# A change to a kernel

A Trainium2 kernel in raw Bass. Each change is traced through the code before it is run; then its result is given, and at the end why.

## The inputs

From the reference program:

~~~python
D_MODEL = 1024
BATCH = 1
SEQ = 256
DEPTH = 2
GRID_W = 64
HEAD_DIM = 64
EPS = 1e-6
ROPE_THETA = 10000.0
Q_BLOCK = 128
NEG_INF = -1e30
NA_HEADS = 4
NA_WIN_ROWS = 8
NA_WIN_COLS = 16
GQA_Q_HEADS = 6
GQA_KV_HEADS = 2
DIL_GROUPS = ((128, 1), (512, 4), (2048, 16))
DIL_HEADS_PER_GROUP = 2
DIL_HEADS = len(DIL_GROUPS) * DIL_HEADS_PER_GROUP
QA_W = NA_HEADS * HEAD_DIM
QB_W = GQA_Q_HEADS * HEAD_DIM
QC_W = DIL_HEADS * HEAD_DIM
KA_W = NA_HEADS * HEAD_DIM
KB_W = GQA_KV_HEADS * HEAD_DIM
KC_W = DIL_HEADS * HEAD_DIM
Q_W = QA_W + QB_W + QC_W
KV_W = KA_W + KB_W + KC_W
N_BRANCHES = 3
GATE_W = N_BRANCHES * D_MODEL
IN_W = Q_W + 2 * KV_W + GATE_W
BR_A = NA_HEADS * HEAD_DIM
BR_B = GQA_Q_HEADS * HEAD_DIM
BR_C = DIL_HEADS_PER_GROUP * HEAD_DIM
BRANCH_W = BR_A + BR_B + BR_C
FFN_DIM = 2816
N_EXPERTS = 8
TOP_K = 2
EXPERT_DIM = 3584
kernel_name = 'hybrid_gated_mixer_encoder'
_drawn_inputs = setup_inputs
def setup_inputs(seed: int = 0) -> dict:
    key = jax.random.key(seed)
    ks = jax.random.split(key, 12)
    n_dense = (DEPTH + 1) // 2
    n_moe = DEPTH // 2
    f32 = jnp.float32
    nrm = jax.random.normal
    x = nrm(ks[0], (BATCH, SEQ, D_MODEL), f32)
    norm_gains = 1.0 + 0.1 * nrm(ks[1], (DEPTH, 2, D_MODEL), f32)
    w_in = nrm(ks[2], (DEPTH, D_MODEL, IN_W), f32) * D_MODEL ** -0.5
    qk_gains = 1.0 + 0.1 * nrm(ks[3], (DEPTH, 3, 2, HEAD_DIM), f32)
    na_rpb = 0.1 * nrm(ks[4], (DEPTH, NA_HEADS, 2 * NA_WIN_ROWS - 1, 2 * NA_WIN_COLS - 1), f32)
    branch_scale = jnp.concatenate([
        jnp.full((BR_A,), BR_A ** -0.5, f32),
        jnp.full((BR_B,), BR_B ** -0.5, f32),
        jnp.full((BR_C,), BR_C ** -0.5, f32)])
    w_branch = nrm(ks[5], (DEPTH, BRANCH_W, D_MODEL), f32) * branch_scale[None, :, None]
    w_out = nrm(ks[6], (DEPTH, D_MODEL, D_MODEL), f32) * D_MODEL ** -0.5
    ffn_w_gu = nrm(ks[7], (n_dense, D_MODEL, 2 * FFN_DIM), f32) * D_MODEL ** -0.5
    ffn_w_down = nrm(ks[8], (n_dense, FFN_DIM, D_MODEL), f32) * FFN_DIM ** -0.5
    moe_router = nrm(ks[9], (n_moe, D_MODEL, N_EXPERTS), f32) * D_MODEL ** -0.5
    moe_w_gu = nrm(ks[10], (n_moe, N_EXPERTS, D_MODEL, 2 * EXPERT_DIM), f32) * D_MODEL ** -0.5
    moe_w_down = nrm(ks[11], (n_moe, N_EXPERTS, EXPERT_DIM, D_MODEL), f32) * EXPERT_DIM ** -0.5
    return {'x': x, 'norm_gains': norm_gains, 'w_in': w_in, 'qk_gains': qk_gains,
            'na_rpb': na_rpb, 'w_branch': w_branch, 'w_out': w_out,
            'ffn_w_gu': ffn_w_gu, 'ffn_w_down': ffn_w_down, 'moe_router': moe_router,
            'moe_w_gu': moe_w_gu, 'moe_w_down': moe_w_down}
def setup_inputs(seed=0):
    import zlib
    import numpy as np
    out = dict(_drawn_inputs(seed))
    spreads = {}
    factors = {}
    for name, (base, spread) in spreads.items():
        noise = np.random.default_rng([zlib.crc32(name.encode()), seed]).standard_normal(out[name].shape)
        drawn = base * np.exp(spread * noise) if base else spread * noise
        out[name] = __import__('jax').numpy.asarray(drawn.astype(out[name].dtype))
    for name, factor in factors.items():
        out[name] = (out[name] * factor).astype(out[name].dtype)
    return out
~~~

## The kernel

This version passes the check below. Parts that the changes do not touch are left out, as marked.

~~~python
from contextlib import ExitStack
import numpy as np
import concourse.bass as bass
from concourse import mybir
F32 = mybir.dt.float32
F32R = mybir.dt.float32r
I32 = mybir.dt.int32
ALU = mybir.AluOpType
ACT = mybir.ActivationFunctionType
AX_X = mybir.AxisListType.X
P = 128
SEQ, D_MODEL, DEPTH = 256, 1024, 2
BLOCKS = SEQ // P
DC = D_MODEL // P
# ... lines 15 to 18 left out
SCALE = HEAD ** -0.5
# ... lines 20 to 37 left out
EXPERTS, EXPERT_DIM = 8, 3584
SLOTS = 96
# ... lines 40 to 51 left out
TOKENS = 32
TOKEN_GROUPS = SLOTS // TOKENS
# ... lines 54 to 57 left out
STREAMS = 4
PARTS = 2
Y_STREAM = D_MODEL // STREAMS
STREAM = (COLS, EXPERT_DIM // STREAMS - COLS)
ACT_COL = (0, STREAM[0])
CHUNKS = [STREAMS * width // P for width in STREAM]
# ... lines 64 to 77 stand in the diff
C_ROPE = C_COLM + GRID_W
C_ZERO = C_ROPE + 2 * 2 * BLOCKS * HEAD
C_END = C_ZERO + D_MODEL
ROWS = SLOTS
NO_ROW = EXPERTS * ROWS
NO_Y = NO_ROW - ROWS
def softmax_units():
    v0 = 0
# ... lines 86 to 102 left out
DUOS = [(v, g) for v in range(NV) for g in range(len(UNITS[2 * v][0]))]
# ... lines 104 to 118 left out
    for layer in range(DEPTH):
        tiles += [("qkv", layer, n) for n in range(QKV_TILES)]
        tiles += [("gate", layer, n) for n in range(GATE_TILES)]
# ... lines 122 to 137 left out
DOWN = down_tiles()
# ... lines 139 to 142 left out
    for part in range(PARTS):
        for kind in "gu":
# ... lines 145 to 153 left out
def build(nc, x_in, norm_gains, w_in, qk_gains, na_rpb, w_branch, w_out, ffn_w_gu, ffn_w_down,
# ... lines 155 to 165 left out
    with ExitStack() as ctx:
        def sb(name, cols, dt=F32, scope=ctx):
            return scope.enter_context(nc.sbuf_tensor(name, [P, cols], dt))
# ... lines 169 to 172 left out
        def sem(name):
            return ctx.enter_context(nc.semaphore(name))
        bank = [ctx.enter_context(nc.psum_tensor(f"bank{i}", [P, 512], F32)) for i in range(8)]
# ... lines 176 to 178 left out
        (b_raw, b_hi), (b2_raw, b_lo) = sb_split("b", DC * SEQ), sb_split("b2", DC * SEQ)
        x_sb = sb("x_sb", BLOCKS * D_MODEL)
        h_sb = sb("h_sb", BLOCKS * D_MODEL)
        cst = sb("cst", C_BAND)
        qk_gain = sb("qk_gain", 6 * HEAD)
# ... lines 184 to 190 stand in the diff
        head_ss = sb("head_ss", BLOCKS * QK_HEADS)
        head_rstd = sb("head_rstd", BLOCKS * QK_HEADS)
        neg_max = sb("neg_max", NU * BLOCKS)
        exp_sum = sb("exp_sum", NU * BLOCKS)
# ... lines 195 to 214 left out
        late = sb("late", D_MODEL)
# ... lines 216 to 227 left out
        hT = [pair(a_hi, a_lo, DC * SEQ, SEQ), pair(b_hi, b_lo, DC * SEQ, SEQ)]
# ... lines 229 to 232 left out
        pickedT = a_raw[:, D_MODEL:D_MODEL + DC * SLOTS].rearrange("p (c t) -> p c t", t=SLOTS)
# ... lines 234 to 246 left out
        rope_a, rope_b = prob_area, probT_rope[:, 0:6 * SEQ]
        probT = probT_rope[:, 0:8 * SEQ].rearrange("p (s e c t) -> p s e c t", s=2, e=2, c=2)
# ... lines 249 to 255 stand in the diff
        esum = exp_sum[:, :].rearrange("p (u b) -> p u b", b=BLOCKS)
        rsum = exp_rsum[:, :].rearrange("p (u b) -> p u b", b=BLOCKS)
        ident = cst[:, C_IDENT:C_IDENT + P]
# ... lines 259 to 265 stand in the diff
        mod16 = attn_cst[:, C_MOD16 - C_BAND:C_COLM - C_BAND]
        colmask = attn_cst[:, C_COLM - C_BAND:C_ROPE - C_BAND]
        rope_cs = attn_cst[:, C_ROPE - C_BAND:C_ZERO - C_BAND].rearrange("p (r s b d) -> p r s b d", r=2, s=2, b=BLOCKS)
        ffn_act = [score_area[:, i * 512:(i + 1) * 512] for i in range(2)]
        at = [TOKEN_GROUPS * STREAM[0]]
# ... lines 271 to 283 stand in the diff
        row_at = rows_f[:, two * EXPERTS:(two + BLOCKS) * EXPERTS].rearrange("p (b e) -> p b e", b=BLOCKS)
        row_f = rows_f[:, (two + BLOCKS) * EXPERTS:]
        pairs = sorting[:, 0:EXPERTS * EXPERTS].rearrange("p (a b) -> p a b", b=EXPERTS)
        count, key, order, lowest, highest, position, cap, margin, is_last = [
# ... lines 288 to 291 left out
            "p (k b) -> p k b", k=2)
# ... lines 293 to 300 stand in the diff
        lo_ready = sem("lo_ready")
        w_used = sem("w_used")
        gainT_done, gainT_ready = sem("gainT_done"), sem("gainT_ready")
        sumsq_done, rstd_ready = sem("sumsq_done"), sem("rstd_ready")
        h_ready, xT_done = sem("h_ready"), sem("xT_done")
        hT_hi_ready, hT_ready = sem("hT_hi_ready"), sem("hT_ready")
# ... lines 307 to 318 left out
        sigmoid_done, y_done, y_read = sem("sigmoid_done"), sem("y_done"), sem("y_read")
# ... lines 320 to 330 stand in the diff
        rows_zeroed, ranks_ready, dispatched, picked_loaded = (
            sem("rows_zeroed"), sem("ranks_ready"), sem("dispatched"), sem("picked_loaded"))
# ... lines 333 to 338 left out
        expert_rank = sem("expert_rank")
# ... lines 340 to 419 left out
        def passes(eng, first_picks, body, next_round=None):
# ... lines 421 to 430 left out
            if OVER:
                eng.wait_ge(most_ready, 1)
                count = eng.value_load(most[0:1, 0:1], min_val=0, max_val=2 * SEQ)
# ... lines 434 to 439 left out
        def _(sp):
# ... lines 441 to 475 left out
            def load_tile(j, e):
# ... lines 477 to 484 left out
                part, first, n = DOWN[t]
# ... lines 486 to 535 left out
            if OVER:
                sp.wait_ge(most_ready, 1)
                count = sp.value_load(most[0:1, 0:1], min_val=0, max_val=2 * SEQ)
# ... lines 539 to 546 left out
        def _(pool):
            steps = [0]
            def own(ins):
                steps[0] += 1
                ins.then_inc(pool_step, 1)
                pool.wait_ge(pool_step, steps[0])
# ... lines 553 to 566 left out
            def norm_power(k):
                for b in range(BLOCKS):
# ... lines 569 to 571 left out
                    nc.gpsimd.tensor_tensor(rstd[:, b:b + 1], first, neg_half[:, 0:1], ALU.pow).then_inc(rstd_ready, 1)
            def head_power(layer, n):
# ... lines 574 to 577 left out
                half = neg_half[:, 0:BLOCKS * (hi - lo)].rearrange("p (b h) -> p b h", b=BLOCKS)
                nc.gpsimd.tensor_tensor(hr[:, :, lo:hi], v, half, ALU.pow).then_inc(head_rstd_ready, 1)
# ... lines 580 to 602 left out
            def bias_mask(layer):
                pool.wait_ge(bias_loaded, 16 * BLOCKS * 2 * NA_HEADS * (layer + 1))
                v = bias_sb[:, :].rearrange("p (n c) -> p n c", c=GRID_W)
                nc.gpsimd.tensor_tensor(v, v, colmask.unsqueeze(1).broadcast_to([P, v.shape[1], GRID_W]),
                                        ALU.add).then_inc(bias_ready, 1)
            for layer in range(DEPTH):
# ... lines 609 to 617 left out
                if layer + 1 < DEPTH:
                    pool.wait_ge(score_masked, MASKED * (layer + 1))
                    load_bias(layer + 1)
                norm_power(2 * layer + 1)
# ... lines 622 to 631 stand in the diff
            own(nc.gpsimd.tensor_scalar(row_at, position.unsqueeze(1).broadcast_to([P, BLOCKS, EXPERTS]),
                                        float(ROWS), None, ALU.mult))
            own(nc.gpsimd.tensor_tensor(row_at, row_at, ranks, ALU.add))
            own(nc.gpsimd.tensor_tensor(rank, ranks, cap.unsqueeze(1).broadcast_to([P, BLOCKS, EXPERTS]), ALU.subtract))
# ... lines 636 to 647 left out
            pool.wait_ge(h_scaled, BLOCKS)
# ... lines 649 to 654 left out
            pool.wait_ge(y_stored, Y_ZEROED + 16 * STREAMS * (EXPERTS - 1))
# ... lines 656 to 659 left out
        def _(act):
            gains_by_layer = qk_gains.rearrange("l a b d -> l (a b d)")
            split = Splitter(act, "hi")
            def norm_squares(k):
                for b in range(BLOCKS):
                    if k == 0:
                        act.wait_ge(x_loaded[b], 16)
                    for half in range(2):
                        if k:
                            act.wait_ge(x_ready, 4 * (k - 1) + 2 * b + half + 1)
                            act.wait_ge(rstd_ready, BLOCKS * k)
                        cols = slice(half * 512, (half + 1) * 512)
                        nc.scalar.activation(h[:, b, cols], x[:, b, cols], ACT.Square, scale=D_MODEL ** -0.5,
                                             accum_out=sumsq[:, 2 * b + half:2 * b + half + 1]).then_inc(sumsq_done, 1)
            def hT_hi(k):
                for c in range(DC):
                    if c < 4:
                        act.wait_ge(xT_done, 4 * k + c + 1)
                    else:
                        act.wait_ge(hT_ready, DC * k + c - 3)
# ... lines 680 to 708 left out
                last_tile = used(layer, "gate", p)
# ... lines 710 to 713 left out
            def exponents(layer, u):
                v, e = divmod(u, 2)
                act.wait_ge(max_ready, NU * layer + u + 1)
                for b in range(BLOCKS):
                    if UNITS[u][3] == "B":
                        src, scale = score_bank(DUOS.index((v, 0)), e)[:, b * SEQ:(b + 1) * SEQ], SCALE
                    else:
                        src, scale = soft(u)[:, b, :], 1.0
# ... lines 722 to 748 left out
            for layer in range(DEPTH):
# ... lines 750 to 798 left out
                split.dense(used(layer, "out", OUT_TILES - 1))
# ... lines 800 to 809 stand in the diff
                        gate_tile = used(layer // 2, "g", s)
                        split.dense(gate_tile + 2)
# ... lines 812 to 817 left out
                        if layer == 0 and s == 6:
                            act.dma_start(picked_rows[NO_ROW:NO_ROW + P, :], constants[:, C_ZERO:C_END]).then_inc(rows_zeroed, 16)
# ... lines 820 to 826 left out
                            act.wait_ge(ffn_act_ready, s - 1)
# ... lines 828 to 843 stand in the diff
                for part in range(PARTS):
                    act.wait_ge(w_used, moe_used(item, MOE_PLACE[("g", part, DC - 1)]))
                    for b in range(groups):
                        nc.scalar.activation(act_cols(b, part), bank[b][:, 0:STREAM[part]], ACT.Silu).then_inc(silu_done, 1)
# ... lines 848 to 850 left out
                if first:
                    act.wait_ge(y_stored, item * 16 * STREAMS + Y_ZEROED)
                for b in order:
# ... lines 854 to 858 left out
                    if not (first and more):
                        nc.scalar.copy(y_hi[:, cols], y_place(b)).then_inc(y_hi_ready, 1)
                    elif b == order[0]:
                        nc.scalar.copy(y_raw[:, cols], y_place(b)).then_inc(last_y_copied, 1)
                    elif b == order[1]:
                        nc.scalar.copy(y_raw[:, cols], y_place(b)).then_inc(y_copied, TOKEN_GROUPS + 1 - groups)
            passes(act, first_picks, expert)
        @block.vector
        def _(dve):
            steps = [0]
            def own(ins):
                steps[0] += 1
                ins.then_inc(dve_step, 1)
                dve.wait_ge(dve_step, steps[0])
            def norm_apply(k):
                for b in range(BLOCKS):
                    dve.wait_ge(rstd_ready, BLOCKS * k + b + 1)
# ... lines 876 to 879 left out
                if k == 0:
                    dve.wait_ge(gainT_done, 1)
                    nc.vector.tensor_copy(gainT[:, :], bank[0][:, 0:2 * DEPTH * DC]).then_inc(gainT_ready, 1)
                    dve.wait_ge(gainT_ready, 1)
                    split.dense(1)
                for c in range(DC):
# ... lines 886 to 889 left out
                    last.then_inc(hT_ready, 1)
# ... lines 891 to 991 left out
            def merge(layer, m):
# ... lines 993 to 998 left out
                if m >= 2:
                    dve.wait_ge(merged_ready, k - 1)
# ... lines 1001 to 1003 left out
                nc.vector.tensor_tensor(gate_yc[s], c[:, 0:SEQ], gatesT[:, 2 * DC + m, :], ALU.mult).then_inc(y_read, 1)
                dve.wait_ge(y_read, k + 1)
                own(nc.vector.tensor_tensor(gate_yab[s], gate_y[s][:, 0, :], gate_y[s][:, 1, :], ALU.add))
                nc.vector.tensor_tensor(gate_sum[s], gate_yab[s], gate_yc[s], ALU.add).then_inc(merged_sum, 1)
            def merged_lo_part(layer, m):
# ... lines 1009 to 1019 stand in the diff
                        dve.wait_ge(residual_done, 3 * k + i + 1)
# ... lines 1021 to 1023 left out
                    nc.vector.tensor_tensor(v, v, bank[i][:, :], ALU.add).then_inc(x_ready, 1)
            split = Splitter(dve, "lo")
            for layer in range(DEPTH):
# ... lines 1027 to 1051 left out
                for m in range(0, DC, 2):
# ... lines 1053 to 1056 left out
                    if not last:
                        split.dense(used(layer, "branch", m // 2) + 2)
                    merged_lo_part(layer, m)
                    merged_lo_part(layer, m + 1)
# ... lines 1061 to 1073 stand in the diff
                        if s >= 2:
                            dve.wait_ge(w_used, used(layer // 2, "d", s - 2))
                        hi, lo = [v[:, s % 2].rearrange("p j t -> p (j t)") for v in ffn_actT]
                        own(nc.vector.tensor_copy(hi, ffn_act[s % 2]))
                        nc.vector.tensor_tensor(lo, ffn_act[s % 2], hi, ALU.subtract).then_inc(ffn_act_ready, 1)
                    last_tile = used(layer // 2, "d", FFN_STEPS - 1)
                    split.dense(last_tile + 1)
                    add_residual(2 * layer + 1, last_tile)
# ... lines 1082 to 1126 stand in the diff
                own(nc.vector.tensor_tensor(pairs, key.unsqueeze(1).broadcast_to([P, EXPERTS, EXPERTS]),
                                            key.unsqueeze(2).broadcast_to([P, EXPERTS, EXPERTS]), ALU.is_lt))
                own(nc.vector.tensor_reduce(order, pairs, AX_X, ALU.add))
# ... lines 1130 to 1135 left out
                nc.vector.scalar_tensor_tensor(out=margin, in0=count, scalar=float(SLOTS), in1=cap,
                                               op0=ALU.add, op1=ALU.subtract).then_inc(position_ready, 1)
                dve.wait_ge(position_ready, 1)
                nc.vector.tensor_reduce(most[:, 0:1], margin, AX_X, ALU.max).then_inc(most_ready, 1)
                own(nc.vector.tensor_tensor(pairs, position.unsqueeze(1).broadcast_to([P, EXPERTS, EXPERTS]),
                                            iota8.unsqueeze(2).broadcast_to([P, EXPERTS, EXPERTS]), ALU.is_equal))
                own(nc.vector.tensor_copy(is_last, pairs[:, EXPERTS - 1, :]))
# ... lines 1143 to 1156 stand in the diff
                    dve.wait_ge(w_used, moe_used(item, MOE_PLACE[("u", part, DC - 1)]))
                    for b in range(groups):
                        dve.wait_ge(silu_done, units(item, first) + (part * groups + b + 1))
                        v = act_cols(b, part)
                        nc.vector.tensor_tensor(v, v, bank[3 + b][:, 0:STREAM[part]], ALU.mult).then_inc(act_ready, 1)
                def act_out(part):
                    for b in range(groups):
                        dve.wait_ge(act_ready, units(item, first) + (part * groups + b + 1))
                        nc.vector.transpose(actT[part][:, b], act_cols(b, part).rearrange("p (t c) -> p c t", t=TOKENS))\
                            .then_inc(actT_ready, 1)
                def add_rows(b):
                    dve.wait_ge(scattered, (on_chip(item) - 1) * BLOCKS + (b + 1))
                    for s in range(STREAMS):
                        v = x[:, b, s * Y_STREAM:(s + 1) * Y_STREAM]
                        nc.vector.scalar_tensor_tensor(out=v, in0=bank[SCATTER_BANKS[b][s]][:, 0:Y_STREAM],
                                                       scalar=gate_now[:, b:b + 1], in1=v,
                                                       op0=ALU.mult, op1=ALU.add).then_inc(banks_read, 1)
                def add_came(i):
                    k, b = divmod(i, BLOCKS)
                    dve.wait_ge(came_ready, 16 * 2 * BLOCKS)
                    nc.vector.scalar_tensor_tensor(out=x[:, b, :], in0=came[i], scalar=(w0, w1)[k][:, b:b + 1], in1=x[:, b, :],
                                                   op0=ALU.mult, op1=ALU.add).then_inc(dve_step, 1)
# ... lines 1179 to 1181 left out
                if scatters:
                    if first:
                        choose_tokens(last_two[:, 0])
                    else:
                        dve.wait_ge(banks_read, (on_chip(item) - 1) * BLOCKS * STREAMS)
                    nc.vector.tensor_copy(gate_now, last_two[:, 1] if first else gate_x[:, e, :]).then_inc(gate_now_ready, 1)
# ... lines 1188 to 1201 left out
                if scatters:
                    for n, b in enumerate(y_order(groups)):
                        cols = slice(b * Y_STREAM, (b + 1) * Y_STREAM)
                        dve.wait_ge(y_hi_ready, y_units(item, first) + (n + 1))
                        nc.vector.tensor_tensor(y_lo[:, cols], y_place(b), y_hi[:, cols], ALU.subtract).then_inc(y_ready, 1)
# ... lines 1207 to 1223 left out
        def _(pe):
# ... lines 1225 to 1234 left out
            def product(place, lhs, rhs, first, last):
                nc.tensor.matmul(place, lhs[0], rhs[0], start=first, stop=False)
                nc.tensor.matmul(place, lhs[0], rhs[1], start=False, stop=False)
                return nc.tensor.matmul(place, lhs[1], rhs[0], start=False, stop=last)
# ... lines 1239 to 1300 left out
            def attention(layer):
# ... lines 1302 to 1323 left out
                        gate_w[0] = dense_tile("gate", layer, p, DC)
# ... lines 1325 to 1390 left out
                def project_out(n):
                    w = dense_tile("out", layer, n, 2)
                    pe.wait_ge(merged_ready, DC * layer + 2 * n + 2)
# ... lines 1394 to 1408 left out
            def dense_ffn(layer):
                def gate_up(s):
                    for g, kind in enumerate("gu"):
# ... lines 1412 to 1414 left out
                        for j in range(2):
                            for c in range(DC):
                                if s == 0 and g == 0 and j == 0:
                                    pe.wait_ge(hT_ready, DC * (2 * layer + 1) + c + 1)
# ... lines 1419 to 1431 left out
                down(FFN_STEPS - 1)
# ... lines 1433 to 1464 stand in the diff
                        last.then_inc(picked_done, 1)
# ... lines 1466 to 1473 left out
            def first_picks(item, first):
                pe.wait_ge(h_scaled, BLOCKS)
                gather(item, first)
            def expert(item, e, more, first):
# ... lines 1478 to 1480 left out
                def places():
                    pe.wait_ge(choose_ready, on_chip(item) + 1)
# ... lines 1483 to 1489 left out
                def up(kind, part, after=None):
                    first_bank, width = 3 * "gu".index(kind), STREAM[part]
# ... lines 1492 to 1500 stand in the diff
                            pe.wait_ge(act_ready, units(item, first) + part * groups)
                        if kind == "u" and part == 0 and c == 0 and scatters:
                            pe.wait_ge(placeT_ready, on_chip(item))
                        for b in range(groups):
                            if kind == "g" and part == 0 and c == 0 and b == TOKEN_GROUPS - 1 and first:
                                pe.wait_ge(last_y_copied, item + 1)
# ... lines 1507 to 1513 left out
                def down(t):
                    w = moe_tile(item, "d", t, 0)
                    if t == 0:
                        if first:
                            pe.wait_ge(y_copied, item * 2 + 2)
                        pe.wait_ge(silu_done, units(item + 1, first))
                        pe.wait_ge(actT_ready, units(item, first) + groups)
                    part, first_chunk, n_chunks = DOWN[t]
# ... lines 1522 to 1560 left out
def constant_table():
    t = np.zeros((P, C_END), np.float32)
    p = np.arange(P)
    t[:, C_IDENT:C_IDENT + P] = np.eye(P)
    t[:, C_TRI:C_TRI + P] = p[:, None] < p[None, :]
# ... lines 1566 to 1572 stand in the diff
        near = np.abs(k[None, :] - (b * P + p)[:, None]) <= side
        t[:, C_BAND + b * SEQ:C_BAND + (b + 1) * SEQ] = np.where(near, 0, NEG)
    t[:, C_MOD4:C_MOD16] = np.where(np.arange(4)[None, :] == (p % 4)[:, None], 0, NEG)
# ... lines 1576 to 1608 left out
        args.append(nc.dram_tensor(name, a.shape, mybir.dt.from_np(a.dtype), kind="ExternalInput").ap())
# ... lines 1610 to 1613 left out
~~~

## The check

Each version is built for the chip and then run in the instruction-level simulator with its race detector on. The run must end, and the outputs must be finite and agree with the reference within bounds. A version can fail by a data race, a semaphore race, a deadlock, NaN or inf, wrong values, a read of memory that it has not written, or a refusal by the build. The simulator fills memory that was never written with NaN and refuses most reads of bytes that still belong to an earlier tile.

## Change 1, to the kernel above

~~~diff
--- before.py
+++ after.py
@@ -64,14 +64,20 @@
 PART_COL = (0, STREAMS * STREAM[0])
 MOE_RING = 16
 SCATTER_BANKS = ((3, 4, 5, 2), (6, 7, 0, 1))
+PICK_BANK = 6
 SINGLES = 4
+RANK_SHIFT = 1000.0
 C_IDENT = 0
 C_TRI = C_IDENT + P
 C_ONES = C_TRI + P
 C_IOTA = C_ONES + P
 C_IOTA8 = C_IOTA + SLOTS
 C_SPARE = C_IOTA8 + EXPERTS
-C_BAND = C_SPARE + 2 * BLOCKS
+C_SUM = C_SPARE + 2 * BLOCKS
+C_BELOW = C_SUM + EXPERTS
+C_SECOND = C_BELOW + EXPERTS * EXPERTS
+C_SHIFTED = C_SECOND + 2 * EXPERTS
+C_BAND = C_SHIFTED + SLOTS
 C_MOD4 = C_BAND + BLOCKS * SEQ
 C_MOD16 = C_MOD4 + 4
 C_COLM = C_MOD16 + 16
@@ -184,7 +190,7 @@
         gain_rows = sb("gain_rows", P)
         gainT = sb("gainT", 2 * DEPTH * DC)
         router_sb = sb("router_sb", DC * EXPERTS)
-        router_hi, router_lo = sb("router_hi", DC * EXPERTS, F32R), sb("router_lo", DC * EXPERTS, F32R)
+        router_wide = sb("router_wide", DC * TOKENS)
         neg_half = sb("neg_half", BLOCKS * QK_HEADS)
         sumsq = sb("sumsq", 2 * BLOCKS)
         rstd = sb("rstd", BLOCKS)
@@ -249,7 +255,7 @@
         tab = probT_rope[:, 6 * SEQ:].rearrange("p (k s b d) -> p k s b d", k=4, s=2, b=BLOCKS)
         qkg = qk_gain[:, :].rearrange("p (a b d) -> p a b d", a=3, b=2)
         gains = gainT[:, :].rearrange("p (k c) -> p k c", c=DC)
-        router, *router_parts = [v[:, :].rearrange("p (c e) -> p c e", c=DC) for v in (router_sb, router_hi, router_lo)]
+        router, router_scaled = [v[:, :].rearrange("p (c e) -> p c e", c=DC) for v in (router_sb, router_wide)]
         ss = head_ss[:, :].rearrange("p (b h) -> p b h", b=BLOCKS)
         hr = head_rstd[:, :].rearrange("p (b h) -> p b h", b=BLOCKS)
         nmax = neg_max[:, :].rearrange("p (u b) -> p u b", b=BLOCKS)
@@ -259,7 +265,11 @@
         tri = cst[:, C_TRI:C_TRI + P]
         ones = cst[:, C_ONES:C_ONES + P]
         iota = cst[:, C_IOTA:C_IOTA + SLOTS]
-        spare_row = cst[:, C_SPARE:C_BAND]
+        spare_row = cst[:, C_SPARE:C_SUM]
+        sum_parts = cst[:, C_SUM:C_BELOW]
+        below = cst[:, C_BELOW:C_SECOND].rearrange("p (e f) -> p e f", f=EXPERTS)
+        at_second, at_first = [cst[:, C_SECOND + i * EXPERTS:C_SECOND + (i + 1) * EXPERTS] for i in range(2)]
+        shifted = cst[:, C_SHIFTED:C_BAND]
         iota8 = cst[:, C_IOTA8:C_IOTA8 + EXPERTS]
         band = attn_cst[:, 0:C_MOD4 - C_BAND].rearrange("p (b k) -> p b k", b=BLOCKS)
         mod4 = attn_cst[:, C_MOD4 - C_BAND:C_MOD16 - C_BAND]
@@ -271,13 +281,14 @@
         def cut(n):
             at[0] += n
             return b_raw[:, at[0] - n:at[0]]
-        gain_row = late[:, :]
+        xT = b_raw[:, :].rearrange("p (b c t) -> p b c t", b=BLOCKS, t=P)
+        logit_parts = b2_raw[:, 0:SEQ]
         choose = cut(BLOCKS * SLOTS).rearrange("p (b t) -> p b t", b=BLOCKS)
-        logitsT = cut(SEQ)[0:EXPERTS, :]
         gate_now = cut(BLOCKS)
         def route_tile(i):
             return route[:, i * BLOCKS * EXPERTS:(i + 1) * BLOCKS * EXPERTS].rearrange("p (b e) -> p b e", b=BLOCKS)
-        lg, eq, cand, is_first, lg2, is_second, sel, gate, rank, gate_t, rank_t = [route_tile(i) for i in range(11)]
+        lg, eq, cand, is_first, beats, is_second, sel, gate, rank, gate_t, rank_t = [route_tile(i) for i in range(11)]
+        duels = b2_raw[:, SEQ:SEQ + 2 * BLOCKS * EXPERTS * EXPERTS].rearrange("p (k b e f) -> p k b e f", k=2, b=BLOCKS, f=EXPERTS)
         rank_x, gate_x = [v.rearrange("p b e -> p (b e)").rearrange("p (e b) -> p e b", b=BLOCKS) for v in (rank_t, gate_t)]
         two = 2 * BLOCKS
         row_of = rows_f[:, 0:two * EXPERTS].rearrange("p (k b e) -> p k b e", k=2, b=BLOCKS)
@@ -293,8 +304,8 @@
         def pick_tile(i):
             return pick[:, i * BLOCKS:(i + 1) * BLOCKS]
         x_loaded, ident_loaded, gains_loaded, cst_loaded = [sem(f"x_block{b}_loaded") for b in range(BLOCKS)], sem("ident_loaded"), sem("gains_loaded"), sem("cst_loaded")
-        router_loaded, router_hi_ready, router_ready = sem("router_loaded"), sem("router_hi_ready"), sem("router_ready")
-        logitsT_done, logitsT_ready = sem("logitsT_done"), sem("logitsT_ready")
+        router_loaded, router_zeroed, router_ready = sem("router_loaded"), sem("router_zeroed"), sem("router_ready")
+        xT_copied, logit_parts_done, logit_parts_ready = [sem("xT_copied_dve"), sem("xT_copied_act")], sem("logit_parts_done"), sem("logit_parts_ready")
         qk_gain_loaded, bias_loaded = sem("qk_gain_loaded"), sem("bias_loaded")
         slot_landed = [sem(f"slot{i}_landed") for i in range(MOE_RING)]
         hi_ready = sem("hi_ready")
@@ -320,11 +331,11 @@
         merged_sum, merged_hi_ready, merged_ready = sem("merged_sum"), sem("merged_hi_ready"), sem("merged_ready")
         residual_done, x_ready = sem("residual_done"), sem("x_ready")
         ffn_silu_done, ffn_act_ready = sem("ffn_silu_done"), sem("ffn_act_ready")
-        logits_done, gap_ready, gap_exp, sel_ready, rank_done, most_ready = (
-            sem("logits_done"), sem("gap_ready"), sem("gap_exp"), sem("sel_ready"), sem("rank_done"), sem("most_ready"))
+        logits_done, gap_ready, gap_exp, sel_ready, rank_done, count_done, most_ready = (
+            sem("logits_done"), sem("gap_ready"), sem("gap_exp"), sem("sel_ready"), sem("rank_done"), sem("count_done"), sem("most_ready"))
         choose_ready, gate_now_ready, picked_done, picked_ready = (
             sem("choose_ready"), sem("gate_now_ready"), sem("picked_done"), sem("picked_ready"))
-        gain_row_loaded, h_scaled = sem("gain_row_loaded"), sem("h_scaled")
+        h_scaled = sem("h_scaled")
         position_ready, who_ready = sem("position_ready"), sem("who_ready")
         y_copied, y_stored, came_ready = sem("y_copied"), sem("y_stored"), sem("came_ready")
         last_y_done, last_y_copied = sem("last_y_done"), sem("last_y_copied")
@@ -622,10 +633,6 @@
                 if layer + 1 < DEPTH:
                     pool.wait_ge(ffn_act_ready, FFN_STEPS // 2)
                     bias_mask(layer + 1)
-            pool.wait_ge(gain_row_loaded, 16)
-            pool.wait_ge(xT_done, 4 * 2 * DEPTH)
-            for b in range(BLOCKS):
-                nc.gpsimd.tensor_tensor(h[:, b, :], h[:, b, :], gain_row, ALU.mult).then_inc(h_scaled, 1)
             pool.wait_ge(ranks_ready, 1)
             pool.wait_ge(position_ready, 1)
             ranks = rank_x.rearrange("p e b -> p b e")
@@ -800,10 +807,9 @@
                 for m in range(DC - 2, DC):
                     merged_hi_part(layer, m)
                 split.dense(used(layer, "out", OUT_TILES - 1) + 2)
+                norm_squares(2 * layer + 1)
                 if layer == DEPTH - 1:
-                    act.wait_ge(merged_ready, DEPTH * DC)
-                    act.dma_start(gain_row, norm_gains[layer, 1].partition_broadcast(P)).then_inc(gain_row_loaded, 16)
-                norm_squares(2 * layer + 1)
+                    break
                 hT_hi(2 * layer + 1)
                 if layer % 2 == 0:
                     for s in range(FFN_STEPS):
@@ -828,16 +834,25 @@
                         nc.scalar.activation(ffn_act[s % 2], ffn_bank(s, 0)[:, :], ACT.Silu)\
                             .then_inc(ffn_silu_done, 1)
                     split.dense(used(layer // 2, "d", FFN_STEPS - 1) + 2)
+            act.wait_ge(xT_done, 4 * (2 * DEPTH - 1) + 3)
+            nc.scalar.copy(xT[:, 1, 0:4, :].rearrange("p c t -> p (c t)"), bank[6][:, :]).then_inc(xT_copied[1], 1)
+            act.wait_ge(xT_done, 4 * 2 * DEPTH)
+            nc.scalar.copy(xT[:, 1, 4:6, :].rearrange("p c t -> p (c t)"), bank[7][:, 0:2 * P]).then_inc(xT_copied[1], 1)
+            for b in range(BLOCKS):
+                act.wait_ge(rstd_ready, BLOCKS * (2 * DEPTH - 1) + b + 1)
+                nc.scalar.activation(h[:, b, :], x[:, b, :], ACT.Copy, scale=rstd[:, b:b + 1]).then_inc(h_scaled, 1)
             act.wait_ge(gap_ready, 1)
             nc.scalar.activation(pick_tile(5), pick_tile(4), ACT.Exp).then_inc(gap_exp, 1)
-            def picked_out(item, n):
+            def picked_out(item, n, first_bank=0):
                 for g in range(2):
                     act.wait_ge(picked_done, item * 2 + (g + 1))
-                    nc.scalar.copy(pickedT[:, 4 * g:4 * g + 4, 0:n],
-                                   bank[g][:, 0:4 * SLOTS].rearrange("p (c t) -> p c t", c=4)[:, :, 0:n])\
-                        .then_inc(picked_ready, 1)
+                    for c in range(4 * g, 4 * g + 4):
+                        at = c % 4 * SLOTS
+                        last = nc.scalar.activation(pickedT[:, c, 0:n], bank[first_bank + g][:, at:at + n], ACT.Copy,
+                                                    scale=gains[:, 2 * DEPTH - 1, c:c + 1])
+                    last.then_inc(picked_ready, 1)
             def first_picks(item, first):
-                picked_out(item, SLOTS)
+                picked_out(item, SLOTS, PICK_BANK if first else 0)
             def expert(item, e, more, first):
                 groups = GROUPS[e] if first else TOKEN_GROUPS
                 order = y_order(groups)
@@ -1009,11 +1024,13 @@
                 dve.wait_ge(merged_hi_ready, DC * layer + m + 1)
                 nc.vector.tensor_tensor(mergedT[1][:, m, :], gate_sum[m % 2], mergedT[0][:, m, :], ALU.subtract)\
                     .then_inc(merged_ready, 1)
-            def split_router():
+            def scale_router():
+                nc.vector.memset(router_wide[:, :], 0.0).then_inc(router_zeroed, 1)
                 dve.wait_ge(router_loaded, 16)
-                nc.vector.tensor_copy(router_hi[:, :], router_sb[:, :]).then_inc(router_hi_ready, 1)
-                dve.wait_ge(router_hi_ready, 1)
-                nc.vector.tensor_tensor(router_lo[:, :], router_sb[:, :], router_hi[:, :], ALU.subtract).then_inc(router_ready, 1)
+                dve.wait_ge(router_zeroed, 1)
+                nc.vector.tensor_tensor(router_scaled[:, :, 0:EXPERTS], router,
+                                        gains[:, 2 * DEPTH - 1, :].unsqueeze(2).broadcast_to([P, DC, EXPERTS]), ALU.mult)\
+                    .then_inc(router_ready, 1)
             def add_residual(k, last_tile):
                 for i in range(4):
                     if i < 3:
@@ -1061,13 +1078,15 @@
                 last_tile = used(layer, "out", OUT_TILES - 1)
                 split.dense(last_tile + 1)
                 add_residual(2 * layer, last_tile)
+                if layer == DEPTH - 1:
+                    break
                 norm_apply(2 * layer + 1)
                 if layer % 2 == 0:
                     for s in range(FFN_STEPS):
                         up_tile = used(layer // 2, "u", s)
                         split.dense(up_tile + 2)
                         if layer == 0 and s == 0:
-                            split_router()
+                            scale_router()
                         dve.wait_ge(ffn_silu_done, s + 1)
                         dve.wait_ge(w_used, up_tile)
                         own(nc.vector.tensor_tensor(ffn_act[s % 2], ffn_act[s % 2], ffn_bank(s, 1)[:, :], ALU.mult))
@@ -1082,45 +1101,60 @@
             v0, i0, v1, i1, gap, ex, den, w0, w1 = [pick_tile(i) for i in range(9)]
             def spread(v):
                 return v.unsqueeze(2).broadcast_to([P, BLOCKS, EXPERTS])
-            def greatest(logits, value, index, onehot):
-                own(nc.vector.tensor_reduce(value, logits, AX_X, ALU.max))
-                own(nc.vector.tensor_tensor(eq, logits, spread(value), ALU.is_ge))
-                own(nc.vector.scalar_tensor_tensor(out=cand, in0=eq, scalar=-float(EXPERTS),
-                                                   in1=iota8.unsqueeze(1).broadcast_to([P, BLOCKS, EXPERTS]),
-                                                   op0=ALU.mult, op1=ALU.add))
-                own(nc.vector.tensor_reduce(index, cand, AX_X, ALU.min))
-                own(nc.vector.tensor_tensor(onehot, cand, spread(index), ALU.is_equal))
-            dve.wait_ge(logitsT_done, 1)
-            nc.vector.tensor_copy(logitsT, bank[0][0:EXPERTS, 0:SEQ]).then_inc(logitsT_ready, 1)
+            for half in range(2):
+                dve.wait_ge(xT_done, 4 * (2 * DEPTH - 1) + half + 1)
+                nc.vector.tensor_copy(xT[:, 0, 4 * half:4 * half + 4, :].rearrange("p c t -> p (c t)"), bank[4 + half][:, :])\
+                    .then_inc(xT_copied[0], 1)
+            dve.wait_ge(xT_done, 4 * 2 * DEPTH)
+            nc.vector.tensor_copy(xT[:, 1, 6:8, :].rearrange("p c t -> p (c t)"), bank[7][:, 2 * P:]).then_inc(xT_copied[0], 1)
+            dve.wait_ge(logit_parts_done, 1)
+            nc.vector.tensor_copy(logit_parts, bank[0][:, 0:SEQ]).then_inc(logit_parts_ready, 1)
             dve.wait_ge(logits_done, 1)
             own(nc.vector.tensor_copy(lg, bank[0][:, SEQ:SEQ + BLOCKS * EXPERTS].rearrange("p (b e) -> p b e", b=BLOCKS)))
-            greatest(lg, v0, i0, is_first)
-            own(nc.vector.scalar_tensor_tensor(out=lg2, in0=is_first, scalar=-3e38, in1=lg, op0=ALU.mult, op1=ALU.add))
-            greatest(lg2, v1, i1, is_second)
-            nc.vector.tensor_tensor(gap, v1, v0, ALU.subtract).then_inc(gap_ready, 1)
-            nc.vector.tensor_tensor(sel, is_first, is_second, ALU.add).then_inc(sel_ready, 1)
-            dve.wait_ge(gap_exp, 1)
-            own(nc.vector.tensor_scalar(den, ex, 1.0, None, ALU.add))
-            own(nc.vector.reciprocal(w0, den))
-            own(nc.vector.tensor_tensor(w1, ex, w0, ALU.mult))
-            own(nc.vector.tensor_tensor(eq, is_first, spread(w0), ALU.mult))
-            own(nc.vector.tensor_tensor(cand, is_second, spread(w1), ALU.mult))
-            own(nc.vector.tensor_tensor(gate, eq, cand, ALU.add))
-            nc.vector.tensor_copy(gate_x, gate.rearrange("p b e -> p e b")).then_inc(y_copied, 2)
-            nc.vector.memset(gate_now, 0.0).then_inc(last_y_copied, 1)
-            dve.wait_ge(rank_done, 1)
-            own(nc.vector.scalar_tensor_tensor(out=rank, in0=bank[1][:, 0:BLOCKS * EXPERTS].rearrange("p (b e) -> p b e", b=BLOCKS),
-                                               scalar=1000.0, in1=sel, op0=ALU.add, op1=ALU.mult))
-            nc.vector.tensor_scalar(rank_x, rank.rearrange("p b e -> p e b"), -1000.0, None, ALU.add).then_inc(ranks_ready, 1)
-            dve.wait_ge(ranks_ready, 1)
-            nc.vector.tensor_copy(count, bank[1][:, BLOCKS * EXPERTS:(BLOCKS + 1) * EXPERTS]).then_inc(expert_rank, 1)
+            won, lost = duels[:, 0], duels[:, 1]
+            square_shape = [P, BLOCKS, EXPERTS, EXPERTS]
+            own(nc.vector.tensor_tensor(won, lg.unsqueeze(2).broadcast_to(square_shape),
+                                        lg.unsqueeze(3).broadcast_to(square_shape), ALU.is_ge))
+            own(nc.vector.tensor_tensor(won, won, below.unsqueeze(1).broadcast_to(square_shape), ALU.mult))
+            own(nc.vector.tensor_tensor(lost, won, won.rearrange("p b e f -> p b f e"), ALU.subtract))
+            own(nc.vector.tensor_reduce(beats, lost, AX_X, ALU.add))
+            nc.vector.tensor_tensor(sel, beats, at_second.unsqueeze(1).broadcast_to([P, BLOCKS, EXPERTS]), ALU.is_le)\
+                .then_inc(sel_ready, 1)
+            own(nc.vector.tensor_tensor(is_first, beats, at_first.unsqueeze(1).broadcast_to([P, BLOCKS, EXPERTS]), ALU.is_equal))
+            dve.wait_ge(sel_ready, 1)
+            own(nc.vector.tensor_tensor(is_second, sel, is_first, ALU.subtract))
             def over_slots(v):
                 return v.unsqueeze(2).broadcast_to([P, BLOCKS, SLOTS])
+            dve.wait_ge(rank_done, 1)
+            own(nc.vector.scalar_tensor_tensor(out=rank, in0=bank[2][:, 0:BLOCKS * EXPERTS].rearrange("p (b e) -> p b e", b=BLOCKS),
+                                               scalar=RANK_SHIFT, in1=sel, op0=ALU.add, op1=ALU.mult))
+            nc.vector.tensor_tensor(choose, shifted.unsqueeze(1).broadcast_to([P, BLOCKS, SLOTS]),
+                                    over_slots(rank[:, :, 0]), ALU.is_equal).then_inc(choose_ready, 1)
+            nc.vector.tensor_scalar(rank_x, rank.rearrange("p b e -> p e b"), -RANK_SHIFT, None, ALU.add).then_inc(ranks_ready, 1)
+            dve.wait_ge(count_done, 1)
+            nc.vector.tensor_copy(count, bank[2][:, BLOCKS * EXPERTS:(BLOCKS + 1) * EXPERTS]).then_inc(expert_rank, 1)
+            own(nc.vector.tensor_tensor(cand, is_second, is_first, ALU.subtract))
+            own(nc.vector.tensor_tensor(cand, cand, lg, ALU.mult))
+            own(nc.vector.tensor_reduce(gap, cand, AX_X, ALU.add))
+            dve.wait_ge(rstd_ready, BLOCKS * 2 * DEPTH)
+            nc.vector.tensor_tensor(gap, gap, rstd[:, :], ALU.mult).then_inc(gap_ready, 1)
+            dve.wait_ge(expert_rank, 1)
+            dve.wait_ge(ranks_ready, 1)
+            nc.vector.memset(gate_now, 0.0).then_inc(last_y_copied, 1)
+            def weigh_tokens():
+                dve.wait_ge(gap_exp, 1)
+                own(nc.vector.tensor_scalar(den, ex, 1.0, None, ALU.add))
+                own(nc.vector.reciprocal(w0, den))
+                own(nc.vector.tensor_tensor(w1, ex, w0, ALU.mult))
+                own(nc.vector.tensor_tensor(eq, is_first, spread(w0), ALU.mult))
+                own(nc.vector.tensor_tensor(cand, is_second, spread(w1), ALU.mult))
+                own(nc.vector.tensor_tensor(gate, eq, cand, ALU.add))
+                nc.vector.tensor_copy(gate_x, gate.rearrange("p b e -> p e b")).then_inc(y_copied, 2)
+                dve.wait_ge(y_copied, 2)
             def choose_tokens(ranks):
                 nc.vector.tensor_tensor(choose, iota.unsqueeze(1).broadcast_to([P, BLOCKS, SLOTS]),
                                         over_slots(ranks), ALU.is_equal).then_inc(choose_ready, 1)
             def sort_experts():
-                dve.wait_ge(expert_rank, 1)
                 own(nc.vector.scalar_tensor_tensor(out=key, in0=count, scalar=float(EXPERTS), in1=iota8,
                                                    op0=ALU.mult, op1=ALU.add))
                 own(nc.vector.memset(key[:, 0:1], float(2 * EXPERTS * SEQ)))
@@ -1143,14 +1177,16 @@
                 own(nc.vector.tensor_tensor(pairs, pairs, iota8.unsqueeze(1).broadcast_to([P, EXPERTS, EXPERTS]), ALU.mult))
                 own(nc.vector.tensor_reduce(key, pairs, AX_X, ALU.add))
                 nc.vector.tensor_copy(who[:, :], key).then_inc(who_ready, 1)
+                weigh_tokens()
                 for k, v in enumerate((rank_x, gate_x)):
                     own(nc.vector.tensor_tensor(last_parts[:, k], v.rearrange("p e b -> p b e"),
                                                 is_last.unsqueeze(1).broadcast_to([P, BLOCKS, EXPERTS]), ALU.mult))
                     own(nc.vector.tensor_reduce(last_two[:, k], last_parts[:, k], AX_X, ALU.add))
             def first_picks(item, first):
-                choose_tokens(rank_x[:, 0, :])
                 if first:
                     sort_experts()
+                else:
+                    choose_tokens(rank_x[:, 0, :])
             def expert(item, e, more, first):
                 groups = GROUPS[e] if first else TOKEN_GROUPS
                 def act_product(part):
@@ -1433,32 +1469,46 @@
             for layer in range(DEPTH):
                 norm_transposes(2 * layer)
                 attention(layer)
+                if layer == DEPTH - 1:
+                    break
                 norm_transposes(2 * layer + 1)
                 if layer % 2 == 0:
                     dense_ffn(layer)
+            k = 2 * DEPTH - 1
+            for b in range(BLOCKS):
+                for half in range(2):
+                    pe.wait_ge(x_ready, 4 * (k - 1) + 2 * b + half + 1)
+                    for c in range(4):
+                        last = nc.tensor.transpose(bank[4 + 2 * b + half][:, c * P:(c + 1) * P],
+                                                   x[:, b, (4 * half + c) * P:(4 * half + c + 1) * P], ident)
+                    last.then_inc(xT_done, 1)
             pe.wait_ge(router_ready, 1)
-            for c in range(DC):
-                pe.wait_ge(hT_ready, DC * (2 * DEPTH - 1) + c + 1)
-                last = product(bank[0][0:EXPERTS, 0:SEQ], [v[:, c, :] for v in router_parts],
-                               [v[:, c, :] for v in hT[1]], c == 0, c == DC - 1)
-            last.then_inc(logitsT_done, 1)
-            pe.wait_ge(logitsT_ready, 1)
+            for half in range(2):
+                pe.wait_ge(xT_copied[0], 2 + half)
+                pe.wait_ge(xT_copied[1], 1 + half)
+                for s in range(STREAMS):
+                    c = 4 * half + s
+                    last = nc.tensor.matmul(bank[0][s * TOKENS:(s + 1) * TOKENS, 0:SEQ], router_scaled[:, c, :], xT[:, :, c, :],
+                                            start=half == 0, stop=half == 1)
+            last.then_inc(logit_parts_done, 1)
+            pe.wait_ge(logit_parts_ready, 1)
             for b in range(BLOCKS):
-                last = nc.tensor.transpose(bank[0][:, SEQ + b * EXPERTS:SEQ + (b + 1) * EXPERTS],
-                                           logitsT[:, b * P:(b + 1) * P], ident[0:EXPERTS, 0:EXPERTS])
+                last = nc.tensor.matmul(bank[0][:, SEQ + b * EXPERTS:SEQ + (b + 1) * EXPERTS],
+                                        logit_parts[:, b * P:(b + 1) * P], sum_parts, start=True, stop=True)
             last.then_inc(logits_done, 1)
             pe.wait_ge(sel_ready, 1)
             sel = route_tile(6)
-            nc.tensor.matmul(bank[1][:, 0:EXPERTS], tri, sel[:, 0, :], start=True, stop=True)
-            nc.tensor.matmul(bank[1][:, EXPERTS:2 * EXPERTS], ones, sel[:, 0, :], start=True, stop=False)
-            nc.tensor.matmul(bank[1][:, EXPERTS:2 * EXPERTS], tri, sel[:, 1, :], start=False, stop=True)
-            nc.tensor.matmul(bank[1][:, 2 * EXPERTS:3 * EXPERTS], ones, sel[:, 0, :], start=True, stop=False)
-            nc.tensor.matmul(bank[1][:, 2 * EXPERTS:3 * EXPERTS], ones, sel[:, 1, :], start=False, stop=True).then_inc(rank_done, 1)
+            nc.tensor.matmul(bank[2][:, 0:EXPERTS], tri, sel[:, 0, :], start=True, stop=True)
+            nc.tensor.matmul(bank[2][:, EXPERTS:2 * EXPERTS], tri, sel[:, 1, :], start=True, stop=False)
+            nc.tensor.matmul(bank[2][:, EXPERTS:2 * EXPERTS], ones, sel[:, 0, :], start=False, stop=True).then_inc(rank_done, 1)
+            nc.tensor.matmul(bank[2][:, 2 * EXPERTS:3 * EXPERTS], ones, sel[:, 0, :], start=True, stop=False)
+            nc.tensor.matmul(bank[2][:, 2 * EXPERTS:3 * EXPERTS], ones, sel[:, 1, :], start=False, stop=True).then_inc(count_done, 1)
             def gather(item, first=False):
                 pe.wait_ge(choose_ready, 1 if first else on_chip(item) + 1)
+                first_bank = PICK_BANK if first else 0
                 for c in range(DC):
                     for b in range(BLOCKS):
-                        last = nc.tensor.matmul(bank[c // 4][:, (c % 4) * SLOTS:(c % 4 + 1) * SLOTS],
+                        last = nc.tensor.matmul(bank[first_bank + c // 4][:, (c % 4) * SLOTS:(c % 4 + 1) * SLOTS],
                                                 h[:, b, c * P:(c + 1) * P], choose[:, b, :],
                                                 start=(b == 0), stop=(b == BLOCKS - 1))
                     if c % 4 == 3:
@@ -1492,9 +1542,11 @@
                     for c in range(DC):
                         w = moe_tile(item, kind, part, c)
                         if kind == "g" and part == 0 and c == 0:
-                            pe.wait_ge(picked_ready, item * 2 + 2)
+                            pe.wait_ge(picked_ready, 1 if first and e == 0 else item * 2 + 2)
                             if not first:
                                 pe.wait_ge(banks_read, (on_chip(item) - 1) * BLOCKS * STREAMS)
+                        if first and e == 0 and kind == "g" and part == 0 and c == DC // 2:
+                            pe.wait_ge(picked_ready, 2)
                         if kind == "g" and part and c == 0:
                             pe.wait_ge(silu_done, units(item, first) + part * groups)
                         if kind == "u" and part and c == 0:
@@ -1566,7 +1618,12 @@
     t[:, C_ONES:C_ONES + P] = 1
     t[:, C_IOTA:C_IOTA + SLOTS] = np.arange(SLOTS)
     t[:, C_IOTA8:C_IOTA8 + EXPERTS] = np.arange(EXPERTS)
-    t[:, C_SPARE:C_BAND] = NO_ROW + P * np.arange(2 * BLOCKS)[None, :] + p[:, None]
+    t[:, C_SPARE:C_SUM] = NO_ROW + P * np.arange(2 * BLOCKS)[None, :] + p[:, None]
+    t[:, C_SUM:C_BELOW] = (p % TOKENS)[:, None] == np.arange(EXPERTS)[None, :]
+    t[:, C_BELOW:C_SECOND] = (np.arange(EXPERTS)[None, :] < np.arange(EXPERTS)[:, None]).reshape(1, -1)
+    t[:, C_SECOND:C_SECOND + EXPERTS] = np.arange(EXPERTS) - (EXPERTS - 2)
+    t[:, C_SECOND + EXPERTS:C_SHIFTED] = np.arange(EXPERTS) - (EXPERTS - 1)
+    t[:, C_SHIFTED:C_BAND] = RANK_SHIFT + np.arange(SLOTS)
     k = np.arange(SEQ)
     side = DIL_GROUPS[0][0] // 2
     for b in range(BLOCKS):
~~~

### Trace

1. The diff, in order:
- Constants: `PICK_BANK = 6`, `RANK_SHIFT`, and new columns `C_SUM` to `C_SHIFTED` in `cst`.
- `router_wide` [P, 256] replaces the split router tiles.
- Views: `sum_parts`, `below`, `at_second`, `at_first`, `shifted`; `xT` over `b_raw`; `logit_parts` and `duels` over `b2_raw`; `logitsT` goes.
- Semaphores: `router_zeroed`, two `xT_copied`, `logit_parts_done/ready`, `count_done`; `gain_row_loaded` goes.
- Pool: the gain multiply of `h` is removed.
- ACT: layer 1 breaks after `norm_squares(3)`, then copies from banks 6 and 7, scales `h`, and `picked_out` applies the gain.
- DVE: `scale_router`, copies from banks 4, 5 and 7, new top-two selection, new order of `choose`, `count` and `gap`, and `weigh_tokens`.
- PE: transposes of `x` into banks 4 to 7, logits in bank 0, ranks in bank 2, first gather in banks 6 and 7, and split `picked_ready` waits.
- The constant table is filled.

2. Are the selection constants right? In `won[e,f]`, `unsqueeze(2)` gives lg[f] and `unsqueeze(3)` gives lg[e], so it is lg[f] >= lg[e], kept for f < e. `lost` sums to (losses to lower f) minus (wins over higher f). True rank is losses to lower f + (7-e) - wins, so `beats` = rank + e - 7. First: e-7, which is `at_first`. First or second: at most e-6, which is `at_second`. Ties favour the lower index. The masks are correct for e = 0, 3 and 7.

3. Who writes the router operand? `memset` fills all 256 columns, `router_zeroed` is waited, and columns 0:8 of each 32 are written from `router` times `gains`. `gainT_ready` was waited in `norm_apply(0)`. The padding is zero, so the 32-row outputs are finite. `sum_parts` has a one where p % 32 == e, so the four streams are added. `rstd` is positive and does not change the order; `gap` is later multiplied by it. Values agree.

4. Do the transposes start in time? k = 3, so waits are `x_ready` 9, 10, 11, 12; `add_residual(2, ...)` gives exactly increments 9 to 12. The DVE has finished its attention work, and PE matmuls complete in program order. `xT_done` reaches 13 to 16, given the base of four per norm in `hT_hi`. The DVE waits 13, 14, 16; ACT waits 15, 16. Every target is reached.

5. Are all parts of `xT` written before the logits? Half 0 waits `xT_copied[0]` 2 and `[1]` 1: block 0 complete and block 1 chunks 0 to 3. Half 1 waits 3 and 2: chunks 6, 7 and 4, 5. Each stream starts its own 32-partition quadrant, so a `start` clears no other stream's bits. The second trip accumulates. This closes.

6. Is one bank of that copy read by two engines together? ACT waits `xT_done` 16 and reads `bank[7][:, 0:2 * P]`. The DVE waits the same 16 and reads `bank[7][:, 2 * P:]`. Both cover all 128 partitions, hence all four quadrants. ACT increments only `xT_copied[1]` and the DVE only `xT_copied[0]`; PE alone waits on them. No ACT wait lies behind the DVE copy and no DVE wait behind the ACT copy. The Trainium skill's PSUM page says ScalarE and VectorE reads of one bank and quadrant collide even at disjoint columns. The columns do not overlap byte for byte, but the bank access is unordered. Once earlier copies have drained, both engines are released by one increment.

7. How does the old norm path treat this? `hT_hi` waits `xT_done` for c < 4 but `hT_ready` for c >= 4, an edge to the DVE. By then the last `xT_done` has already been waited for. The bank layout is left out, so this only suggests deliberate separation of ACT and DVE bank reads.

8. Is bank 2 safe around the ranks? PE puts `rank_done` on the matmul ending columns 8:16. It then issues two matmuls into columns 16:24 with no wait and puts `count_done` on the last. The DVE passes `rank_done` and reads `bank[2][:, 0:BLOCKS * EXPERTS]`. That read and the count writes share bank 2 and all quadrants, and neither waits for the other. The old code placed `rank_done` after the count matmuls. The `start=True` clears only bits, so the rank values stay; the bank access itself is the conflict, TensorE write against VectorE read. `count` is read after `count_done` and closes alone.

9. Does bank 2 reuse by the first expert close? Its group b = 2 waits `last_y_copied` 1, incremented by the `gate_now` memset after `expert_rank` was waited. The count read is complete by then. Bank 0 was read for `lg` before `sel_ready`. Closed.

10. First gather: PE waits `choose_ready` 1 and `h_scaled` 2, and writes banks 6 and 7, whose copies ended before the logits. ACT picks from the same banks and raises `picked_ready` to 1 then 2; PE waits 1 before chunk 0 and 2 before chunk 4. `choose` overlays `xT`, whose PE reads ended before `logit_parts_done`. Closed.

11. `h`: `norm_squares(3)` writes it, and ACT waits `rstd_ready` 7 and 8 before the scaled copy; those depend on `sumsq_done`. The gain moves to `pickedT`, where chunk c takes `gains[:, 3, c:c + 1]`. Rows sent through DRAM lack it too and pass through `picked_out` if the omitted line in `expert` calls it, as the parameter suggests.

12. Deadlock? `weigh_tokens` waits `gap_exp`, for which ACT needs only `gap_ready`, issued earlier by the DVE. `y_copied` reaches 2 in `weigh_tokens`, before the first `down` needs it. No cycle appears.

13. Arithmetic, counts and memory ownership hold. Two unordered bank accesses remain: ACT against DVE reads on bank 7, met first and released together, and PE count writes against the DVE rank read on bank 2. Both are disjoint in bytes, so a detector that compares only addresses would accept them. By the bank rule the forecast is a bank conflict, with real doubt about that strictness.

Verdict before the run: it fails with a data race (chance of passing: 50 in 100).

### Result

The version failed with a data race.

~~~text
PsumBankConflict: PSUM bank conflict (core 0): Activation READ(bank7) and the earlier DVE READ(bank7) both use PSUM bank 7, partitions 0-31, and nothing orders them: the earlier instruction is DVE instruction #534 and engine Activation is only synchronized with DVE instructions through #531.
Prior Instruction I-5837 : DVE TensorCopy wait:S[xT_done]>=16 out=[dt.float32@b_set+1792:[[2048, 128], [1, 256]]] in=[dt.float32@bank7_set+256:[[512, 128], [1, 256]]]  update:S[xT_copied_dve]++1
Current Instruction I-4488 : ACT TensorCopy wait:S[xT_done]>=16 out=[dt.float32@b_set+1536:[[2048, 128], [1, 256]]] in=[dt.float32@bank7_set:[[512, 128], [1, 256]]]  update:S[xT_copied_act]++1
~~~

## Trying a fix

Step 6 found it: both `xT_done` >= 16 copies read bank 7, and Activation knows DVE only through #531, not #534. The DVE must wait for ACT's second `xT_copied[1]`. Step 8's bank 2 overlap needs the count matmuls held until `choose_ready` proves the rank read complete.

~~~diff
--- before.py
+++ after.py
@@ -1107,4 +1107,5 @@
                     .then_inc(xT_copied[0], 1)
             dve.wait_ge(xT_done, 4 * 2 * DEPTH)
+            dve.wait_ge(xT_copied[1], 2)
             nc.vector.tensor_copy(xT[:, 1, 6:8, :].rearrange("p c t -> p (c t)"), bank[7][:, 2 * P:]).then_inc(xT_copied[0], 1)
             dve.wait_ge(logit_parts_done, 1)
@@ -1502,4 +1503,5 @@
             nc.tensor.matmul(bank[2][:, EXPERTS:2 * EXPERTS], tri, sel[:, 1, :], start=True, stop=False)
             nc.tensor.matmul(bank[2][:, EXPERTS:2 * EXPERTS], ones, sel[:, 0, :], start=False, stop=True).then_inc(rank_done, 1)
+            pe.wait_ge(choose_ready, 1)
             nc.tensor.matmul(bank[2][:, 2 * EXPERTS:3 * EXPERTS], ones, sel[:, 0, :], start=True, stop=False)
             nc.tensor.matmul(bank[2][:, 2 * EXPERTS:3 * EXPERTS], ones, sel[:, 1, :], start=False, stop=True).then_inc(count_done, 1)
~~~

ACT's two copies need only `xT_done`, so the DVE's wait for 2 on `xT_copied[1]` ends. The DVE completes the rank read through `own` before it issues `choose`, which needs no count, so PE's wait for `choose_ready` 1 ends and the later `count_done` wait follows. No count or space changes. The remaining risk is a fault hidden behind the first, such as an overlay on `b_raw` whose earlier users are left out. Chance of passing: 81 in 100.

The patched version passed the check.

The pass confirms that the DVE wait orders the bank 7 reads in the simulator; no chip run was made. The bank 2 hunk was not tested alone, so the run does not show that the check needed it. By the printed lines each edge orders its pair, so the two bank 7 copies can no longer overlap, nor can the count matmuls and the rank read. Waiting for `count_done` before the rank read would also close bank 2, though `choose` would then also wait for the count matmuls.

## Why change 1 failed

The rule agrees with the Trainium skill's PSUM page: two engines may not access one bank and 32-partition quadrant unordered, even to read disjoint columns. Before the change, `hT_hi(3)` waited `hT_ready` for c >= 4, an edge to the DVE, likely the protection, since the bank layout is left out; `rank_done` followed the count matmuls.

A chip is exposed too: that page measures overlapping ScalarE and VectorE reads as `PSUM_COLLISION`, mostly with wrong data.

The trace in hindsight. Step 6 decided it. Step 10's clause that the bank 6 and 7 copies "ended before the logits" holds for the finished logits, not for all of their matmuls: the half 0 matmuls wait only for `xT_copied[0]` 2 and `xT_copied[1]` 1, and only half 1 waits for 3 and 2. The later gather is ordered either way.

Step 13's doubt over strictness is settled for two reads with disjoint bytes. Step 8's conflict, bank 2 count writes against the rank read, follows from the printed lines, but no run reported it. The patched version orders that pair too, so its pass does not show whether the check would have refused it.

Step 7 drew on a left-out bank layout, and step 11 on left-out lines for `sumsq_done` and the call of `picked_out`.

To carry over. When a change splits the evacuation of one PSUM bank between ScalarE and VectorE and both read the same 32-partition quadrant, look for an edge, direct or through another engine, from one read to the other: a shared wait on the producer and disjoint columns do not order them. When a done-increment moves ahead of later matmuls, check that those matmuls either leave the bank and quadrants of the released reader alone or are ordered against its read.
